# A change to a kernel

A Trainium2 kernel in Tile. Each change is traced through the code before it is run; then its result is given, and at the end why.

## The inputs

From the reference program:

~~~python
D_MODEL = 1024
BATCH = 1
SEQ = 512
DEPTH = 1
CHUNK = 64
LEFT_CHUNKS = 8
BAND = LEFT_CHUNKS + 1
EPS = 1e-5
D_FF = 2816
SSD_HEADS = 16
SSD_HEAD_DIM = 64
SSD_INNER = SSD_HEADS * SSD_HEAD_DIM
SSD_GROUPS = 2
SSD_STATE = 128
CONV_WIDTH = 4
CONV_DIM = SSD_INNER + 2 * SSD_GROUPS * SSD_STATE
ATT_HEADS = 8
ATT_HEAD_DIM = 64
ATT_INNER = ATT_HEADS * ATT_HEAD_DIM
MAX_REL = 256
MIX_WIDTH = SSD_INNER + ATT_INNER
PROJ_DIM = SSD_INNER + CONV_DIM + SSD_HEADS + 3 * ATT_INNER
kernel_name = "hybrid_ssd_chunkattn_macaron_block"
_drawn_inputs = setup_inputs
def setup_inputs(seed: int = 0) -> dict:
    key = jax.random.key(seed)
    ks = jax.random.split(key, 24)
    def nrm(k, shape, scale):
        return jax.random.normal(k, shape, jnp.float32) * scale
    def gain(k, n):
        return 1.0 + nrm(k, (DEPTH, n), 0.02)
    u = jax.random.uniform(ks[10], (DEPTH, SSD_HEADS), jnp.float32)
    dt0 = jnp.exp(u * (np.log(0.1) - np.log(0.001)) + np.log(0.001))
    dt_bias = dt0 + jnp.log(-jnp.expm1(-dt0))
    a_log = jnp.log(jax.random.uniform(ks[11], (DEPTH, SSD_HEADS), jnp.float32, 1.0, 16.0))
    return {
        "x": nrm(ks[0], (BATCH, SEQ, D_MODEL), 1.0),
        "ffn1_norm": gain(ks[1], D_MODEL),
        "ffn1_w_gate": nrm(ks[2], (DEPTH, D_MODEL, D_FF), D_MODEL ** -0.5),
        "ffn1_w_up": nrm(ks[3], (DEPTH, D_MODEL, D_FF), D_MODEL ** -0.5),
        "ffn1_w_down": nrm(ks[4], (DEPTH, D_FF, D_MODEL), D_FF ** -0.5),
        "mix_norm": gain(ks[5], D_MODEL),
        "w_in": nrm(ks[6], (DEPTH, D_MODEL, PROJ_DIM), D_MODEL ** -0.5),
        "conv_w": nrm(ks[7], (DEPTH, CONV_WIDTH, CONV_DIM), CONV_WIDTH ** -0.5),
        "conv_b": nrm(ks[8], (DEPTH, CONV_DIM), 0.02),
        "dt_bias": dt_bias,
        "a_log": a_log,
        "d_skip": 1.0 + nrm(ks[12], (DEPTH, SSD_HEADS), 0.1),
        "ssd_norm": gain(ks[13], SSD_INNER),
        "rel_bias": nrm(ks[14], (DEPTH, ATT_HEADS, 2 * MAX_REL + 1), 0.1),
        "w_out": nrm(ks[15], (DEPTH, MIX_WIDTH, D_MODEL), MIX_WIDTH ** -0.5),
        "ffn2_norm": gain(ks[16], D_MODEL),
        "ffn2_w_gate": nrm(ks[17], (DEPTH, D_MODEL, D_FF), D_MODEL ** -0.5),
        "ffn2_w_up": nrm(ks[18], (DEPTH, D_MODEL, D_FF), D_MODEL ** -0.5),
        "ffn2_w_down": nrm(ks[19], (DEPTH, D_FF, D_MODEL), D_FF ** -0.5),
        "final_norm": 1.0 + nrm(ks[20], (D_MODEL,), 0.02),
    }
def setup_inputs(seed=0):
    import zlib
    import numpy as np
    out = dict(_drawn_inputs(seed))
    spreads = {}
    factors = {'ffn1_norm': 5.128,
     'mix_norm': 2.827,
     'conv_b': 13.781,
     'ssd_norm': 25.174,
     'rel_bias': 24.893,
     'ffn2_norm': 22.628,
     'final_norm': 25.744,
     'd_skip': 36.316}
    for name, (base, spread) in spreads.items():
        noise = np.random.default_rng([zlib.crc32(name.encode()), seed]).standard_normal(out[name].shape)
        drawn = base * np.exp(spread * noise) if base else spread * noise
        out[name] = __import__('jax').numpy.asarray(drawn.astype(out[name].dtype))
    for name, factor in factors.items():
        out[name] = (out[name] * factor).astype(out[name].dtype)
    return out
~~~

## The kernel

This version passes the check below. Parts that the changes do not touch are left out, as marked.

~~~python
from contextlib import ExitStack
import concourse.bass as bass
import concourse.tile as tile
from concourse import mybir
from concourse._compat import with_exitstack
from concourse.masks import make_identity
F32 = mybir.dt.float32
F32R = mybir.dt.float32r
I32 = mybir.dt.int32
AF = mybir.ActivationFunctionType
ALU = mybir.AluOpType
P = 128
SEQ = 512
D = 1024
KD = D // P
DFF = 2816
NF = DFF // P
EPS = 1e-5
NH = 16
HD = 64
AH = 8
NC = SEQ // P
NEG = -3.0e38
# ... lines 24 to 26 left out
NL = 3
C_F1, C_MIX, C_F2, C_FIN, C_SSD = 0, 8, 16, 24, 32
C_CW, C_CB, C_DS, C_DTB, C_AL = 40, 88, 100, 108, 124
NPAR = 140
@with_exitstack
def hybrid_block(ctx: ExitStack, tc, xT, par, wgu1, wd1, win, wdt, wv, wo, rbt, wgu2, wd2, out):
    nc = tc.nc
    V, S, G, T = nc.vector, nc.scalar, nc.gpsimd, nc.tensor
    pool = ctx.enter_context(tc.tile_pool(name="sb", bufs=1))
    psp = ctx.enter_context(tc.tile_pool(name="ps", bufs=1, space=bass.MemoryType.PSUM))
    uid = [0]
    def sb(tag, shape, dt=F32, bufs=1):
        uid[0] += 1
        return pool.tile(shape, dt, tag=tag, name=f"{tag}_{uid[0]}", bufs=bufs)
    def mmps():
        uid[0] += 1
        return psp.tile([P, SEQ], F32, tag="mm", name=f"mm_{uid[0]}", bufs=3)
    def aux():
        uid[0] += 1
        return psp.tile([P, SEQ], F32, tag="aux", name=f"aux_{uid[0]}", bufs=5)
    def f(ap):
        return ap.bitcast(F32)
# ... lines 49 to 62 left out
    cst = sb("s48", [P, 3, P], F32R)
    gt, onl = cst[:, 0], cst[:, 1:3]
    G.affine_select(out=tri, in_=ones, pattern=[[1, P]], base=0, channel_multiplier=-1,
                    compare_op=ALU.is_ge, fill=0.0)
    gtf = sb("fa", [P, P], bufs=3)
    G.affine_select(out=gtf, in_=ones, pattern=[[-1, P]], base=-1, channel_multiplier=1,
                    compare_op=ALU.is_ge, fill=0.0)
# ... lines 70 to 74 left out
    S.copy(out=onl, in_=onf)
    def load(dram, n, c):
        raw = sb("raw", [P, n, c], bufs=4)
        nc.sync.dma_start(out=raw, in_=dram)
        return raw
    def wsplit(src):
        hi = sb("whi", list(src.shape), F32R, bufs=4)
        S.copy(out=hi, in_=src)
        lo = sb("wlo", list(src.shape), F32R, bufs=4)
        V.tensor_tensor(out=lo, in0=src, in1=f(hi), op=ALU.subtract)
        return hi, lo
    class Job:
        def __init__(self, split, *moves):
            self.split, self.moves, self.parts = split, list(moves), None
        def move(self, ahead, force=False):
            while self.moves and (force or ahead <= self.moves[0][0]):
                lead, after, fn = self.moves[0]
                if after and after.parts is None:
                    assert not force
                    return
                fn()
                self.moves.pop(0)
    class Stream:
        def __init__(self):
            self.jobs, self.done, self.used, self.look = [], 0, 0, 3
        def add(self, dram, n, c):
            sub = SEQ // c
            raw = []
            jobs = []
            for a in range(0, n, sub):
                moves = [(5, None, lambda: raw.append(load(dram, n, c)))] if a == 0 else []
                jobs.append(Job(lambda a=a: wsplit(raw[0][:, a:min(n, a + sub)]), *moves))
            self.jobs += jobs
        def get(self):
            i = self.used
            self.used += 1
            while self.done < min(len(self.jobs), i + 1 + self.look):
                job = self.jobs[self.done]
                job.move(0, True)
                job.parts = job.split()
                self.done += 1
            for n in range(self.done, min(len(self.jobs), i + 12)):
                self.jobs[n].move(n - i)
            return self.jobs[i].parts
    ws = Stream()
    def mm3(ps, sh, sl, mh, ml, start, stop, skip=False):
        T.matmul(ps, lhsT=sh, rhs=mh, start=start, stop=False, skip_group_check=skip)
        T.matmul(ps, lhsT=sh, rhs=ml, start=False, stop=False, skip_group_check=skip)
        T.matmul(ps, lhsT=sl, rhs=mh, start=False, stop=stop, skip_group_check=skip)
    def split_act(src, wcol, hi, lo):
        S.activation(out=hi, in_=src, func=AF.Copy, scale=wcol)
        V.scalar_tensor_tensor(out=lo, in0=src, scalar=wcol, in1=f(hi), op0=ALU.mult, op1=ALU.subtract)
    def add_squares(acc, src, first, eng=None):
        if first:
            S.activation(out=acc, in_=src, func=AF.Square)
        else:
            sq = sb("fh", [P, SEQ], bufs=2)
            S.activation(out=sq, in_=src, func=AF.Square)
            (eng or V).tensor_tensor(out=acc, in0=acc, in1=sq, op=ALU.add)
    def rsqrt_tiny(v, n):
        t = sb("rq_t", [P, n], I32)
        V.tensor_scalar(out=t, in0=v.bitcast(I32), scalar1=1, scalar2=None, op0=ALU.logical_shift_right)
        y = sb("rq_y", [P, n], I32)
        V.tensor_scalar(out=y, in0=t, scalar1=-1.0, scalar2=float(0x5F3759DF), op0=ALU.mult, op1=ALU.add)
        yf = y.bitcast(F32)
        for i in range(3):
            q = sb("rq_q", [P, n])
            V.tensor_tensor(out=q, in0=yf, in1=yf, op=ALU.mult)
            r = sb("rq_r", [P, n])
            V.scalar_tensor_tensor(out=r, in0=q, scalar=-0.5, in1=v, op0=ALU.mult, op1=ALU.mult)
            y2 = sb(f"rq_o{i % 2}", [P, n])
            V.scalar_tensor_tensor(out=y2, in0=r, scalar=1.5, in1=yf, op0=ALU.add, op1=ALU.mult)
            yf = y2
        return yf
    def rstd_rows(ps, m, n):
        v = sb("rq_v", [P, m])
        V.tensor_scalar(out=v, in0=ps[:, 0:m], scalar1=1.0 / n, scalar2=EPS, op0=ALU.mult, op1=ALU.add)
        return rsqrt_tiny(v, m)
    def rstd_begin(acc, n):
        ps = aux()
        for t in range(NC):
            T.matmul(ps[:, t:t + 1], lhsT=acc[:, t * P:(t + 1) * P], rhs=ones[:, 0:1], start=True, stop=True)
        r = rstd_rows(ps, NC, n)
        return diag_parts(r, NC, sb("s51", [P, NC, P], F32R), sb("acc", [P, NC, P], F32R)), r
    def diag_parts(r, n, dh, dl):
        W3 = [P, n, P]
        rh = sb("rq_h", [P, n], F32R)
        V.tensor_copy(out=rh, in_=r)
        rl = sb("rq_t", [P, n])
        V.tensor_tensor(out=rl, in0=r, in1=f(rh), op=ALU.subtract)
        for d, c in ((dh, f(rh)), (dl, rl)):
            V.tensor_tensor(out=d, in0=ident.unsqueeze(1).broadcast_to(W3), in1=c.unsqueeze(2).broadcast_to(W3),
                            op=ALU.mult)
        return dh, dl
    def spread(ps, dg):
        for n, d in enumerate(dg):
            T.matmul(ps, lhsT=onesr, rhs=d.rearrange("p a b -> p (a b)"), start=(n == 0), stop=(n == 1))
    def rstd_end(dg):
        pb = aux()
        spread(pb, dg)
        rs = sb("rstd", [P, SEQ], bufs=2)
        S.copy(out=rs, in_=pb)
        return rs
    def xw_pair(k):
        t = sb(f"xw{k}", [P, 2, SEQ], F32R)
        return t[:, 0], t[:, 1]
    def xw_tiles():
        p = [xw_pair(k) for k in range(KD)]
        return [hi for hi, _ in p], [lo for _, lo in p]
    wide = {}
    GROUPS = {22: 8, 36: 4, 40: 4, 44: 4, 52: 4}
    def group(i):
        for g, n in GROUPS.items():
            if g <= i < g + n:
                return g
        return None
    def wide_tile(g, dt=F32R):
        if g not in wide or wide[g][0] != dt:
            wide[g] = dt, sb(f"s{g}", [P, GROUPS[g], SEQ], dt)
        return wide[g][1]
    def slot(i, shape=None, dt=F32R):
        g = group(i)
        if g is not None:
            t = wide_tile(g, dt)[:, i - g]
            if shape:
                t = t[:, 0:shape[1] * shape[2]].rearrange("p (a b) -> p a b", a=shape[1])
            return t
        return sb(f"s{i}", shape or [P, SEQ], dt)
    def xw_slot(k):
        return lambda: xw_pair(k)
    HS = SEQ // 2
    LO, HI = slice(0, HS), slice(HS, SEQ)
    ND = NF // 2
    HSLOT = (22, 26, 36, 44)
    BLOCKS = ((0, 4), (4, 8), (8, 11))
    turn = [0]
    def usplit(src):
        i = turn[0] % 4
        turn[0] += 1
        hi = sb(f"xw{2 * i}", list(src.shape), F32R)
        S.copy(out=hi, in_=src)
        lo = sb(f"xw{2 * i + 1}", list(src.shape), F32R)
        V.tensor_tensor(out=lo, in0=src, in1=f(hi), op=ALU.subtract)
        return hi, lo
    def program(n_last):
        out = [("P", p, d) for p, d in (("A11", 0), ("A21", 0), ("A12", 0), ("P5", 1), ("P1", 1), ("A22", 0), ("P6", 1),
                                        ("P2", 1), ("P7", 1))]
        for d in range(2, ND):
            out += [("P", p, e) for p, e in (("P5", d), ("P1", d), ("P3", d - 1), ("P4", d - 1), ("P6", d), ("P2", d),
                                             ("P7", d))]
            for n in range(2):
                if d == BLOCKS[n][1]:
                    out += [("D", n, o, c) for o in range(KD) for c in range(2)]
        out += [("D", 2, 0, 0), ("P", "P3", ND - 1), ("P", "P4", ND - 1), ("D", 2, 1, 0), ("D", 2, 0, 1), ("D", 2, 1, 1)]
        return out + [("D", 2, o, c) for o in range(2, KD - n_last) for c in range(2)]
    def ffn_weights(wgu, wd, n_last=0):
        bufs, jobs = {}, {}
        def view(d):
            if d not in bufs:
                t = wide_tile((40, 52)[d // 2 % 2], F32)[:, 2 * (d % 2):2 * (d % 2) + 2]
                bufs[d] = t.rearrange("p a (k c) -> p a k c", c=P)
            return bufs[d]
        def plain(key, src):
            def go():
                bufs[key] = sb("raw", [P, 2, 4, P], bufs=4)
                nc.sync.dma_start(out=bufs[key], in_=src)
            return go
        def first(d):
            return lambda: nc.sync.dma_start(out=view(d), in_=wgu[d, 2])
        def more(get, src):
            return lambda: G.dma_start(out=get(), in_=src, accum_op=ALU.add)
        for step in program(n_last):
            if step[0] == "P":
                p, d = step[1:]
                sum_ = lambda d=d: view(d)
                A = wgu[d]
                if p[0] == "A":
                    n = ("A11", "A12", "A21", "A22").index(p)
                    j = Job(lambda p=p: usplit(bufs[p]), (5, None, plain(p, A[n])))
                elif p == "P1":
                    j = Job(lambda d=d: usplit(bufs["g", d]), (5, None, plain(("g", d), A[0])))
                elif p == "P2":
                    j = Job(lambda d=d: usplit(bufs["g2", d]), (4, None, plain(("g2", d), A[1])))
                elif p == "P4":
                    j = Job(lambda d=d: usplit(bufs["u2", d]), (4, None, plain(("u2", d), A[3])))
                elif p == "P5":
                    j = Job(lambda d=d: usplit(view(d)), (10, jobs.get(("P3", d - 4)), first(d)),
                            (7, None, more(sum_, A[3])))
                elif p == "P6":
                    j = Job(lambda d=d: usplit(view(d)), (6, jobs["P5", d], more(sum_, A[0])))
                elif p == "P7":
                    j = Job(lambda d=d: usplit(bufs["g", d]), (6, jobs["P1", d], more(lambda d=d: bufs["g", d], A[2])))
                else:
                    j = Job(lambda d=d: usplit(view(d)), (6, jobs["P6", d], more(sum_, A[1])))
                jobs[p, d] = j
                ws.jobs.append(j)
            else:
                n, o, c = step[1:]
                if c == 0:
                    a, b = 2 * BLOCKS[n][0], 2 * BLOCKS[n][1]
                    at = len(ws.jobs)
                    ws.add(wd[o, :, a:b, :], b - a, P)
                    late = ws.jobs.pop() if (n, o) in ((2, 0), (2, 1)) else None
                    if late:
                        jobs["late", o] = late
                elif ("late", o) in jobs and n == 2:
                    ws.jobs.append(jobs["late", o])
    class XCombos:
        def __init__(self, wcol):
            self.wcol = wcol
            it = iter(list(range(4, 22)) + list(range(30, 36)))
            two = lambda: (slot(next(it)), slot(next(it)))
            self.b1, self.b2, self.t23 = [[two() for _ in range(4)] for _ in range(3)]
            self.xw = wide_tile(22, F32)
        def half(self, t, j):
            return [p[:, (j % 2) * HS:(j % 2 + 1) * HS] for p in t[j // 2]]
        def col(self, k):
            return pt[:, self.wcol + k:self.wcol + k + 1]
        def base(self, src, k):
            split_act(src, self.col(k), *(self.b1 + self.b2)[k])
        def weigh(self, src, k):
            if k < 4:
                S.activation(out=self.xw[:, k], in_=src, func=AF.Copy, scale=self.col(k))
            else:
                V.tensor_scalar(out=self.xw[:, k], in0=src, scalar1=self.col(k), scalar2=None, op0=ALU.mult)
        def sum1(self):
            x1 = self.xw[:, 0:4]
            V.tensor_tensor(out=x1[:, :, LO], in0=x1[:, :, LO], in1=x1[:, :, HI], op=ALU.subtract)
        def sums23(self):
            x1, x2 = self.xw[:, 0:4], self.xw[:, 4:8]
            V.tensor_tensor(out=x1[:, :, HI], in0=x2[:, :, HI], in1=x1[:, :, HI], op=ALU.subtract)
            V.scalar_tensor_tensor(out=x2[:, :, HI], in0=x2[:, :, HI], scalar=-1.0, in1=x1[:, :, LO], op0=ALU.mult,
                                   op1=ALU.subtract)
        def sum4(self):
            x2 = self.xw[:, 4:8]
            V.scalar_tensor_tensor(out=x2[:, :, LO], in0=x2[:, :, HI], scalar=-1.0, in1=x2[:, :, LO], op0=ALU.mult,
                                   op1=ALU.subtract)
        def split(self, d, src):
            S.copy(out=d[0], in_=src)
            V.tensor_tensor(out=d[1], in0=src, in1=f(d[0]), op=ALU.subtract)
        def parts1(self):
            for k in range(4):
                self.split([p[:, HI] for p in self.b1[k]], self.xw[:, k, LO])
        def two(self, dst):
            return [p.rearrange("p (a b) -> p a b", a=2) for p in dst]
        def parts23(self, k):
            self.split(self.two(self.t23[k]), self.xw[:, k::4, HI])
        def parts4(self):
            self.t4 = [(slot(2 * i), slot(2 * i + 1)) for i in range(2)]
            for i in range(2):
                self.split(self.two(self.t4[i]), self.xw[:, 4 + 2 * i:6 + 2 * i, LO])
        def moving(self, p, k):
            if p == "P4":
                return self.half(self.t4, k)
            if p[0] == "A":
                return (self.b1, self.b2)[p in ("A12", "A22")][k]
            t, h = {"P1": (self.b1, LO), "P5": (self.b1, HI), "P2": (self.b2, LO), "P3": (self.b2, HI),
                    "P6": (self.t23, HI), "P7": (self.t23, LO)}[p]
            return [a[:, h] for a in t[k]]
    def ffn(xc, early, after, last=None, n_last=0):
        st = {}
        hh, hl = {}, {}
        rs = []
        early = early(rs)
        def h_tiles(d):
            q = HSLOT[d % 4]
            th, tl = [wide_tile(group(q))[:, i - group(q):i - group(q) + 2] for i in (q, q + 2)]
            for j in range(2):
                hh[2 * d + j], hl[2 * d + j] = th[:, j], tl[:, j]
            return th, tl
        def plain(p):
            if not st:
                st["A1"], st["A2"] = [mmps(), mmps()], [aux(), aux()]
            wh, wl = ws.get()
            for k in range(4):
                for j in range(2):
                    mm3(st["A" + p[1]][j], wh[:, j, k], wl[:, j, k], *xc.moving(p, k), p[2] == "1" and k == 0,
                        p[2] == "2" and k == 3)
        def plain_end():
            th, tl = h_tiles(0)
            for j in range(2):
                a = sb("fa", [P, SEQ], bufs=3)
                V.tensor_tensor(out=a, in0=st["A1"][j], in1=rs[0], op=ALU.mult)
                s = sb("fs", [P, SEQ], bufs=2)
                S.activation(out=s, in_=a, func=AF.Silu)
                V.tensor_tensor(out=s, in0=s, in1=rs[1], op=ALU.mult)
                h = sb("fh", [P, SEQ], bufs=2)
                V.scalar_tensor_tensor(out=h, in0=st["A2"][j], scalar=-1.0, in1=s, op0=ALU.mult, op1=ALU.mult)
                S.copy(out=th[:, j], in_=h)
                V.tensor_tensor(out=tl[:, j], in0=h, in1=f(th[:, j]), op=ALU.subtract)
            del st["A1"], st["A2"]
        def run(p, d):
            if d not in st:
                st[d] = dict(X=mmps(), L=aux(), H=aux(), c=slot(49 + 2 * (d % 2), None, F32))
            e = st[d]
            wh, wl = ws.get()
            ps = e[{"P2": "L", "P5": "H", "P3": "H"}.get(p, "X")]
            for j in range(2):
                for k in range(4):
                    mh, ml = xc.moving(p, k)
                    for n, (sw, m) in enumerate(((wh, mh), (wh, ml), (wl, mh))):
                        T.matmul(ps[:, j * HS:(j + 1) * HS], lhsT=sw[:, j, k], rhs=m,
                                 start=(p in ("P1", "P2", "P5") and j == 0 and k == 0 and n == 0),
                                 stop=(k == 3 and n == 2), skip_group_check=True)
            if p == "P1":
                e["a"] = sb("fa", [P, SEQ], bufs=3)
                S.copy(out=e["a"], in_=ps)
            elif p == "P6":
                e["b"] = sb("fu", [P, SEQ], bufs=2)
                S.copy(out=e["b"], in_=ps)
            elif p == "P7":
                S.copy(out=e["c"], in_=ps)
                V.tensor_tensor(out=e["a"], in0=e["L"], in1=e["a"], op=ALU.add)
                V.tensor_tensor(out=e["c"], in0=e["H"], in1=e["c"], op=ALU.add)
            elif p == "P3":
                V.tensor_tensor(out=e["b"], in0=e["H"], in1=e["b"], op=ALU.add)
                e["s"] = []
                for t, h in (("a", LO), ("b", HI)):
                    g = e[t].rearrange("p (j a) -> p j a", j=2)
                    V.tensor_tensor(out=g, in0=g, in1=rs[0][:, h].unsqueeze(1).broadcast_to([P, 2, HS]), op=ALU.mult)
                    s = sb("fs", [P, SEQ], bufs=2)
                    S.activation(out=s, in_=e[t], func=AF.Silu)
                    s3 = s.rearrange("p (j a) -> p j a", j=2)
                    V.tensor_tensor(out=s3, in0=s3, in1=rs[1][:, h].unsqueeze(1).broadcast_to([P, 2, HS]), op=ALU.mult)
                    e["s"].append(s)
            elif p == "P4":
                th, tl = h_tiles(d)
                for u, s, h in ((ps, e["s"][0], LO), (e["c"], e["s"][1], HI)):
                    t = sb("fh", [P, SEQ], bufs=2)
                    V.tensor_tensor(out=t, in0=u, in1=s, op=ALU.mult)
                    t3 = t.rearrange("p (j a) -> p j a", j=2)
                    S.copy(out=th[:, :, h], in_=t3)
                    V.tensor_tensor(out=tl[:, :, h], in0=t3, in1=f(th[:, :, h]), op=ALU.subtract)
                del st[d]
        def add(o, ps):
            V.tensor_tensor(out=x[:, o], in0=x[:, o], in1=ps, op=ALU.add)
        pss = {}
        for i, step in enumerate(program(n_last)):
            if step[0] == "P":
                if step[1][0] == "A":
                    plain(step[1])
                else:
                    run(*step[1:])
                if next(early, None):
                    plain_end()
                continue
            n, o, c = step[1:]
            if c == 0:
                pss[o] = mmps()
            a, b = 2 * BLOCKS[n][0], 2 * BLOCKS[n][1]
            wh, wl = ws.get()
            for k in range(a + 4 * c, min(a + 4 * c + 4, b)):
                mm3(pss[o], wh[:, (k - a) % 4], wl[:, (k - a) % 4], hh[k], hl[k], k == a, k == b - 1)
            if c == 1:
                add(o, pss[o])
                if n == 2:
                    after(o)
        if last:
            a, b = 2 * BLOCKS[2][0], 2 * BLOCKS[2][1]
            last([hh[k] for k in range(a, b)], [hl[k] for k in range(a, b)])
    x2, accs = [], []
    def after1(o):
        if o == 0:
            x2.extend(xw_tiles())
            accs.append(sb("acc", [P, SEQ]))
        split_act(x[:, o], pt[:, C_MIX + o:C_MIX + o + 1], x2[0][o], x2[1][o])
        add_squares(accs[0], x[:, o], o == 0)
    ffn_weights(wgu1, wd1)
    raw0 = sb("raw", [P, 2, 4, P], bufs=4)
    for n in range(2):
        nc.sync.dma_start(out=x[:, 2 * n], in_=xT[:, 2 * n])
        nc.sync.dma_start(out=raw0[:, :, 2 * n:2 * n + 2], in_=wgu1[0, 0, :, :, 2 * n:2 * n + 2])
        nc.sync.dma_start(out=x[:, 2 * n + 1], in_=xT[:, 2 * n + 1])
    ws.jobs[1].move(0, True)
    nc.sync.dma_start(out=x[:, 4:6], in_=xT[:, 4:6])
    ws.jobs[2].move(0, True)
    nc.sync.dma_start(out=x[:, 6:8], in_=xT[:, 6:8])
    S.dma_start(out=dtw, in_=wdt)
    dwb = sb("s50", [P, 2, KD, 32], F32R)
    dw, dw0 = dwb[:, 0], dwb[:, 1]
    G.memset(f(dw0), 0.0)
    xc1 = XCombos(C_F1)
    def first_unit():
        turn[0] = 1
        hi, lo = [sb(f"xw{i}", [P, 2, 4, P], F32R) for i in range(2)]
        for n in range(2):
            xc1.base(x[:, 2 * n], 2 * n)
            k = slice(2 * n, 2 * n + 2)
            S.copy(out=hi[:, :, k], in_=raw0[:, :, k])
            V.tensor_tensor(out=lo[:, :, k], in0=raw0[:, :, k], in1=f(hi[:, :, k]), op=ALU.subtract)
            xc1.base(x[:, 2 * n + 1], 2 * n + 1)
        return hi, lo
    ws.jobs[0] = Job(first_unit)
    def rstd_both(rs, dg):
        pb = aux()
        spread(pb, dg)
        for scale in (1.0, -0.5):
            r = sb("rstd", [P, SEQ], bufs=2)
            S.activation(out=r, in_=pb, func=AF.Copy, scale=scale)
            rs.append(r)
    def early(xc, rs, acc, squares):
        for k in range(KD):
            xc.weigh(x[:, k], k)
        xc.sum1()
        ws.look = max(ws.look, 2)
        yield
        xc.parts1()
        squares(range(0, 4))
        ws.look = 3
        yield
        xc.sums23()
        for k in range(4):
            xc.parts23(k)
        squares(range(4, KD))
        yield
        dg, _ = rstd_begin(acc, D)
        yield
        xc.sum4()
        yield
        rstd_both(rs, dg)
        yield True
        xc.parts4()
        yield
    def early1(rs):
        for k in range(4, 8):
            xc1.base(x[:, k], k)
        yield
        acc = sb("acc", [P, SEQ])
        yield from early(xc1, rs, acc, lambda ks: [add_squares(acc, x[:, k], k == 0, G) for k in ks])
        S.copy(out=dw[:, :, 0:16], in_=dtw)
        S.copy(out=dw0[:, :, 0:16], in_=dtw)
        V.tensor_tensor(out=dw[:, :, 16:32], in0=dtw, in1=f(dw[:, :, 0:16]), op=ALU.subtract)
        yield
    ws.look = 1
    ffn(xc1, early1, after1)
    xh, xl = x2
    ZT, XT, BT, CT, QT, KT = 0, 8, 16, 18, 20, 24
    order = []
    for g in range(2):
        order += [BT + g, CT + g] + [XT + 4 * g + i for i in range(4)]
    for t in FILL1 + FILL2:
        order += ['v'] if t == 'v' else [ZT + int(t[1])] if t[0] == 'z' else [QT + int(t[1]), KT + int(t[1])]
    for t in order:
        if t == 'v':
            for i in range(4):
                ws.add(wv[:, 2 * i:2 * i + 2, :], 2, SEQ)
        else:
            ws.add(win[t], KD, P)
    for o in range(KD):
        ws.add(wo[o, :, 0:8, :], 8, P)
    for o in range(0, KD, 2):
        ws.add(wo[o:o + 2, :, 8:12, :].rearrange("o p k c -> p o k c"), 2, 4 * P)
    def proj_gen(ah, al, done):
        ps = mmps()
        for k in range(KD):
            if k % 4 == 0:
                wh, wl = ws.get()
            mm3(ps, wh[:, k % 4], wl[:, k % 4], ah[k], al[k], k == 0, k == KD - 1)
            if k % 2 == 1 and k < KD - 1:
                yield
        done(ps)
        yield
    def conv(ci, dst, ps):
        u = sb("fa", [P, SEQ], bufs=3)
        V.tensor_tensor(out=u, in0=ps, in1=rs, op=ALU.mult)
        y = sb("fs", [P, SEQ], bufs=2)
        def cw(j):
            return pt[:, C_CW + 12 * j + ci:C_CW + 12 * j + ci + 1]
# ... lines 543 to 549 left out
    def bc(g):
        tiles = [slot(8 + 4 * g + i, None, F32) for i in range(2)]
        gens = [proj_gen(xh, xl, lambda ps, i=i: conv(8 + 2 * i + g, tiles[i], ps)) for i in range(2)]
        for i in (0, 0, 0, 1, 1, 1, 0, 1):
            next(gens[i], None)
            yield
        bf.append(tiles[0])
        cf.append(tiles[1])
# ... lines 558 to 561 left out
        th = slot(10 + 4 * g, [P, NC - 1, P], F32)
# ... lines 563 to 569 left out
        V.tensor_tensor(out=t, in0=pa.rearrange("p (c l) -> p c l", c=NC),
                        in1=tri.unsqueeze(1).broadcast_to([P, NC, P]), op=ALU.mult)
        cbm.append(t)
    Y = [slot(i, None, F32) for i in range(8)]
    def gate(i, ps):
        a = sb("fa", [P, SEQ], bufs=3)
        V.tensor_tensor(out=a, in0=ps, in1=rs, op=ALU.mult)
        z = sb("fs", [P, SEQ], bufs=2)
        S.activation(out=z, in_=a, func=AF.Silu)
        V.tensor_tensor(out=Y[i], in0=Y[i], in1=z, op=ALU.mult)
        add_squares(acc3, Y[i], i == 0)
# ... lines 581 to 599 left out
        V.tensor_tensor(out=xd.rearrange("p (h d) -> p h d", h=8), in0=pa.rearrange("p (h d) -> p h d", h=8),
                        in1=dt[:, c, heads].unsqueeze(2).broadcast_to([P, 8, HD]), op=ALU.mult)
# ... lines 602 to 605 left out
    def ssd_mask(st):
# ... lines 607 to 609 left out
        for q in range(2):
# ... lines 611 to 614 left out
            E = slot(40 + q, None, F32)
# ... lines 616 to 650 left out
        py = aux()
# ... lines 652 to 697 left out
        V.scalar_tensor_tensor(out=a, in0=ps, scalar=(-(HD ** -0.5), 1.0)[n], in1=rs, op0=ALU.mult, op1=ALU.mult)
# ... lines 699 to 716 left out
    def qk_gen(j):
        for n in range(2):
            yield from proj_gen(xh, xl, lambda ps: do_qk(j, n, ps))
    def fill_by(names):
        for t in names:
            if t == 'v':
                yield from do_v()
            elif t[0] == 'z':
                yield from proj_gen(xh, xl, lambda ps: gate(int(t[1]), ps))
            else:
                yield from qk_gen(int(t[1]))
    def fill1():
        yield from bc(1)
        for i in range(4, 8):
            yield from proj_gen(xh, xl, lambda ps: conv(i, Y[i], ps))
        yield from fill_by(FILL1)
    class Filler:
        def __init__(self, gen, total, slots):
            self.gen, self.rate, self.due = gen, total / slots, 0.0
        def __call__(self):
            self.due += self.rate
            while self.due >= 0.5:
                self.due -= 1.0
                next(self.gen, None)
# ... lines 741 to 745 left out
    for _ in range(3):
        next(bc0)
    dg, r = rstd_begin(accs[0], D)
    rcol = sb("rcol", [P, NC])
    V.tensor_copy(out=rcol, in_=r)
    for _ in range(3):
        next(bc0)
    rs = rstd_end(dg)
    acc3 = sb("acc", [P, SEQ])
    dtr = slot(44, None, F32)
    V.tensor_tensor(out=dtr[0:32], in0=ps[0:32], in1=rs[0:32], op=ALU.mult)
# ... lines 757 to 763 left out
    V.tensor_tensor(out=v0, in0=pa4[:, :, 0:16], in1=pt[:, C_DTB:C_DTB + 16].unsqueeze(1).broadcast_to(W4), op=ALU.add)
    vv = dtt[:, 1]
    V.tensor_tensor(out=vv, in0=v0, in1=pa4[:, :, 16:32], op=ALU.add)
    ab = dtt[:, 2]
    V.scalar_tensor_tensor(out=ab, in0=vv, scalar=-1.0, in1=vv, op0=ALU.mult, op1=ALU.max)
# ... lines 769 to 771 left out
    V.tensor_scalar(out=d2, in0=e, scalar1=2.0, scalar2=None, op0=ALU.add)
    r2 = dtt[:, 5]
    V.reciprocal(out=r2, in_=d2)
    zr = dtt[:, 6]
    V.tensor_tensor(out=zr, in0=e, in1=r2, op=ALU.mult)
    z2 = dtt[:, 7]
    V.tensor_tensor(out=z2, in0=zr, in1=zr, op=ALU.mult)
    hs = sb("dt8", W4)
    V.tensor_scalar(out=hs, in0=z2, scalar1=2.0 / 17.0, scalar2=None, op0=ALU.mult)
    for n in (15, 13, 11, 9, 7, 5, 3):
        V.scalar_tensor_tensor(out=hs, in0=hs, scalar=2.0 / n, in1=z2, op0=ALU.add, op1=ALU.mult)
    lp = dtt[:, 2]
    V.scalar_tensor_tensor(out=lp, in0=hs, scalar=2.0, in1=zr, op0=ALU.add, op1=ALU.mult)
    dt = sb("dt9", W4)
    V.scalar_tensor_tensor(out=dt, in0=vv, scalar=0.0, in1=lp, op0=ALU.max, op1=ALU.add)
# ... lines 787 to 789 left out
    V.scalar_tensor_tensor(out=dtA, in0=dt, scalar=-1.0, in1=ea.unsqueeze(1).broadcast_to(W4), op0=ALU.mult, op1=ALU.mult)
    dah = sb("dt11", W4, F32R)
    V.tensor_copy(out=dah, in_=dtA)
    dal = sb("dt12", W4, F32R)
    V.tensor_tensor(out=dal, in0=dtA, in1=f(dah), op=ALU.subtract)
    cd = sb("dt13", W4)
    dout = sb("dt14", W4)
    for _ in bc0:
        pass
    for i in range(4):
        for _ in proj_gen(xh, xl, lambda ps: conv(i, Y[i], ps)):
# ... lines 801 to 829 left out
    for _ in fill.gen:
        pass
    ath, atl = [], []
    def bias_tile(hd):
        traw = sb("fu", [P, SEQ], bufs=2)
        S.dma_start(out=traw, in_=rbt[hd])
        tb = sb("fh", [P, SEQ], bufs=2)
        G.tensor_scalar(out=tb, in0=traw, scalar1=-1.0, scalar2=None, op0=ALU.mult)
        G.memset(tb[0:HD, SEQ - HD:SEQ], -NEG)
        return tb
# ... lines 840 to 850 left out
        V.tensor_tensor_reduce(out=sc[:, 0:w], in0=psx[:, 0:w], in1=st["tb"][:, SEQ - w:SEQ], scale=1.0,
                               scalar=3.0e38, op0=ALU.add, op1=ALU.min, accum_out=mn)
# ... lines 853 to 856 left out
        V.reciprocal(out=ri, in_=sm)
        V.tensor_scalar(out=pr[:, 0:w], in0=pr[:, 0:w], scalar1=ri, scalar2=None, op0=ALU.mult)
# ... lines 859 to 865 left out
        for n, (t, src) in enumerate(((wide_tile(36), None), (wide_tile(40), wide_tile(36)))):
# ... lines 867 to 887 left out
        V.tensor_tensor(out=t[rows], in0=po[rows], in1=t[rows], op=ALU.add)
        S.copy(out=ath[j][rows], in_=t[rows])
        V.tensor_tensor(out=atl[j][rows], in0=t[rows], in1=f(ath[j][rows]), op=ALU.subtract)
    def fill2():
        dg, _ = rstd_begin(acc3, D)
        gh, gl = [], []
        total = 8 * len(FILL2)
        for n, _ in enumerate(fill_by(FILL2)):
# ... lines 896 to 902 left out
            yield
        def done(o, ps):
            t = sb("fa", [P, SEQ], bufs=3)
            V.tensor_tensor(out=t, in0=ps, in1=rs3, op=ALU.mult)
            V.tensor_tensor(out=x[:, o], in0=x[:, o], in1=t, op=ALU.add)
        for o in range(KD):
            yield from proj_gen(gh, gl, lambda ps: done(o, ps))
    steps = [dict(hd=hd, i=i) for hd in range(AH) for i in (3, 2, 1, 0)]
    fill = Filler(fill2(), RATE2, 2 * len(steps))
    LAG, VLAG = 2, 1
    for n in range(len(steps) + LAG + VLAG):
        if n < len(steps):
            st = steps[n]
            st["tb"] = bias_tile(st["hd"]) if st["i"] == 3 else steps[n - 1]["tb"]
            att_scores(st)
        m = n - LAG - VLAG
        if m >= 0 and steps[m]["i"] == 0:
            att_values(steps[m]["hd"])
        m = n - LAG
        if 0 <= m < len(steps):
            att_transpose(steps[m])
            fill()
        fill()
    for _ in fill.gen:
        pass
    ffn_weights(wgu2, wd2, NL)
    xc3 = XCombos(C_F2)
    accs.append(sb("acc", [P, SEQ]))
    for o in range(KD):
        wh, wl = ws.get()
        ps = mmps()
        for k in range(4):
            a = slice(k * P, (k + 1) * P)
            mm3(ps, wh[:, 0, a], wl[:, 0, a], ath[k], atl[k], k == 0, k == 3)
        V.tensor_tensor(out=x[:, o], in0=x[:, o], in1=ps, op=ALU.add)
        xc3.base(x[:, o], o)
        add_squares(accs[1], x[:, o], o == 0, G)
    def early2(rs):
        yield
        yield from early(xc3, rs, accs[1], lambda ks: None)
    def after2(o):
        if o == 0:
            accs.append(sb("acc", [P, SEQ]))
        add_squares(accs[2], x[:, o], o == 0)
        S.activation(out=x[:, o], in_=x[:, o], func=AF.Copy, scale=pt[:, C_FIN + o:C_FIN + o + 1])
        if o == 0:
            S.activation(out=sb("rq_o0", [P, 1]), in_=ones[:, 0:1], func=AF.Sqrt)
    def last2(hh, hl):
        n_k = len(hh)
        a = 2 * BLOCKS[2][0]
        wt = []
        for n, o in enumerate(range(KD - NL, KD)):
            raw = load(wd2[o, :, a:a + n_k, :], n_k, P)
            hi, lo = [sb(f"xw{i}", [P, n_k, P], F32R) for i in (2 * n, 2 * n + 1)]
            S.copy(out=hi, in_=raw)
            V.tensor_tensor(out=lo, in0=raw, in1=f(hi), op=ALU.subtract)
            wt.append((hi, lo))
        H = SEQ // 2
        sq = sb("fh", [P, SEQ], bufs=2)
        for half in range(2):
            ts_ = slice(half * H, half * H + H)
            for n, o in enumerate(range(KD - NL, KD)):
                ps = mmps()
                hi, lo = wt[n]
# ... lines 967 to 990 left out
            V.scalar_tensor_tensor(out=r, in0=q, scalar=-0.5, in1=v, op0=ALU.mult, op1=ALU.mult)
            rs = sb("rq_o0", [P, 2])
            V.scalar_tensor_tensor(out=rs, in0=r, scalar=1.5, in1=y, op0=ALU.add, op1=ALU.mult)
            dg = sb("fa", [P, 2, P], bufs=3)
            V.tensor_tensor(out=dg, in0=ident.unsqueeze(1).broadcast_to([P, 2, P]),
                            in1=rs.unsqueeze(2).broadcast_to([P, 2, P]), op=ALU.mult)
            pb = aux()
            T.matmul(pb[:, 0:H], lhsT=ones, rhs=dg.rearrange("p a b -> p (a b)"), start=True, stop=True)
            for k0, k1 in ((0, 3), (3, 6), (6, 8)):
                V.tensor_tensor(out=x[:, k0:k1, ts_], in0=x[:, k0:k1, ts_],
                                in1=pb[:, 0:H].unsqueeze(1).broadcast_to([P, k1 - k0, H]), op=ALU.mult)
                (nc.sync if k0 != 3 else S).dma_start(out=out[:, k0:k1, ts_], in_=x[:, k0:k1, ts_])
    ffn(xc3, early2, after2, last=last2, n_last=NL)
def _layout(i):
    import numpy as np
    g = {k: np.asarray(v) for k, v in i.items()}
    a = {}
    def tiles(w):
        K, M = w.shape
        return np.ascontiguousarray(w.reshape(K // P, P, M // P, P).transpose(2, 1, 0, 3))
    def cols(v):
        return v.reshape(-1, P).T
    a["xT"] = np.ascontiguousarray(g["x"][0].T.reshape(KD, P, SEQ).transpose(1, 0, 2))
    rep = lambda v: np.broadcast_to(v[None, :], (P, v.shape[0]))
    a["par"] = np.ascontiguousarray(np.concatenate(
        [cols(g["ffn1_norm"][0]), cols(g["mix_norm"][0]), cols(g["ffn2_norm"][0]), cols(g["final_norm"]),
         cols(g["ssd_norm"][0])] + [cols(g["conv_w"][0, j]) for j in range(4)] +
        [cols(g["conv_b"][0]), cols(np.repeat(g["d_skip"][0], HD)), rep(g["dt_bias"][0]), rep(g["a_log"][0])], axis=1))
    for n in (1, 2):
        a[f"wgu{n}"] = np.ascontiguousarray(np.concatenate(
            [tiles(g[f"ffn{n}_w_{w}"][0]).reshape(NF // 2, 2, P, 2, 4, P).transpose(0, 3, 2, 1, 4, 5)
             for w in ("gate", "up")], axis=1))
        a[f"wd{n}"] = tiles(g[f"ffn{n}_w_down"][0])
    w = g["w_in"][0]
    a["win"] = tiles(np.concatenate([w[:, 0:2560], w[:, 2576:3600]], axis=1))
    a["wdt"] = np.ascontiguousarray(w[:, 2560:2576].reshape(KD, P, 16).transpose(1, 0, 2))
    a["wv"] = np.ascontiguousarray(w[:, 3600:4112].reshape(KD, P, SEQ).transpose(1, 0, 2))
    a["wo"] = tiles(g["w_out"][0])
    rel = np.clip(np.arange(P)[:, None] + 384 - np.arange(SEQ)[None, :], -256, 256) + 256
    a["rbt"] = np.ascontiguousarray(g["rel_bias"][0][:, rel])
    return a
_ORDER = ["xT", "par", "wgu1", "wd1", "win", "wdt", "wv", "wo", "rbt", "wgu2", "wd2"]
def kernel(**inputs):
# ... lines 1034 to 1040 left out
    args = [nc.dram_tensor(n, arrays[n].shape, _mybir.dt.from_np(arrays[n].dtype), kind="ExternalInput").ap()
            for n in _ORDER]
    args.append(nc.dram_tensor("outT", (P, KD, SEQ), F32, kind="ExternalOutput").ap())
# ... lines 1044 to 1049 left out
~~~

## The check

Each version is built for the chip and then run in the instruction-level simulator with its race detector on. The run must end, and the outputs must be finite and agree with the reference within bounds. A version can fail by a data race, a semaphore race, a deadlock, NaN or inf, wrong values, a read of memory that it has not written, or a refusal by the build. The simulator fills memory that was never written with NaN and refuses most reads of bytes that still belong to an earlier tile. Tile gives a tile its slot at its first write; tiles of one tag take their slots in the order in which the code first writes them, while other ready work may be reordered; a deadlock over slots is found when the kernel is built.

## Change 1, to the kernel above

~~~diff
--- before.py
+++ after.py
@@ -124,13 +124,13 @@
     def split_act(src, wcol, hi, lo):
         S.activation(out=hi, in_=src, func=AF.Copy, scale=wcol)
         V.scalar_tensor_tensor(out=lo, in0=src, scalar=wcol, in1=f(hi), op0=ALU.mult, op1=ALU.subtract)
-    def add_squares(acc, src, first, eng=None):
+    def add_squares(acc, src, first):
         if first:
             S.activation(out=acc, in_=src, func=AF.Square)
         else:
             sq = sb("fh", [P, SEQ], bufs=2)
             S.activation(out=sq, in_=src, func=AF.Square)
-            (eng or V).tensor_tensor(out=acc, in0=acc, in1=sq, op=ALU.add)
+            V.tensor_tensor(out=acc, in0=acc, in1=sq, op=ALU.add)
     def rsqrt_tiny(v, n):
         t = sb("rq_t", [P, n], I32)
         V.tensor_scalar(out=t, in0=v.bitcast(I32), scalar1=1, scalar2=None, op0=ALU.logical_shift_right)
@@ -216,10 +216,14 @@
         lo = sb(f"xw{2 * i + 1}", list(src.shape), F32R)
         V.tensor_tensor(out=lo, in0=src, in1=f(hi), op=ALU.subtract)
         return hi, lo
-    def program(n_last):
-        out = [("P", p, d) for p, d in (("A11", 0), ("A21", 0), ("A12", 0), ("P5", 1), ("P1", 1), ("A22", 0), ("P6", 1),
-                                        ("P2", 1), ("P7", 1))]
-        for d in range(2, ND):
+    def program(plain, n_last):
+        if plain == 1:
+            out = [("A11", 0), ("A21", 0), ("A12", 0), ("P1", 1), ("P5", 1), ("A22", 0), ("P6", 1), ("P2", 1), ("P7", 1)]
+        else:
+            out = [(a, d) for d in range(plain) for a in ("A11", "A21", "A12", "A22")]
+            out += [(p, plain) for p in ("P5", "P1", "P6", "P2", "P7")]
+        out = [("P", p, d) for p, d in out]
+        for d in range(plain + 1, ND):
             out += [("P", p, e) for p, e in (("P5", d), ("P1", d), ("P3", d - 1), ("P4", d - 1), ("P6", d), ("P2", d),
                                              ("P7", d))]
             for n in range(2):
@@ -227,14 +231,14 @@
                     out += [("D", n, o, c) for o in range(KD) for c in range(2)]
         out += [("D", 2, 0, 0), ("P", "P3", ND - 1), ("P", "P4", ND - 1), ("D", 2, 1, 0), ("D", 2, 0, 1), ("D", 2, 1, 1)]
         return out + [("D", 2, o, c) for o in range(2, KD - n_last) for c in range(2)]
-    def ffn_weights(wgu, wd, n_last=0):
+    def ffn_weights(wgu, wd, plain, n_last=0):
         bufs, jobs = {}, {}
         def view(d):
             if d not in bufs:
                 t = wide_tile((40, 52)[d // 2 % 2], F32)[:, 2 * (d % 2):2 * (d % 2) + 2]
                 bufs[d] = t.rearrange("p a (k c) -> p a k c", c=P)
             return bufs[d]
-        def plain(key, src):
+        def whole(key, src):
             def go():
                 bufs[key] = sb("raw", [P, 2, 4, P], bufs=4)
                 nc.sync.dma_start(out=bufs[key], in_=src)
@@ -243,22 +247,22 @@
             return lambda: nc.sync.dma_start(out=view(d), in_=wgu[d, 2])
         def more(get, src):
             return lambda: G.dma_start(out=get(), in_=src, accum_op=ALU.add)
-        for step in program(n_last):
+        for step in program(plain, n_last):
             if step[0] == "P":
                 p, d = step[1:]
                 sum_ = lambda d=d: view(d)
                 A = wgu[d]
                 if p[0] == "A":
                     n = ("A11", "A12", "A21", "A22").index(p)
-                    j = Job(lambda p=p: usplit(bufs[p]), (5, None, plain(p, A[n])))
+                    j = Job(lambda k=(p, d): usplit(bufs[k]), (6, None, whole((p, d), A[n])))
                 elif p == "P1":
-                    j = Job(lambda d=d: usplit(bufs["g", d]), (5, None, plain(("g", d), A[0])))
+                    j = Job(lambda d=d: usplit(bufs["g", d]), (6, None, whole(("g", d), A[0])))
                 elif p == "P2":
-                    j = Job(lambda d=d: usplit(bufs["g2", d]), (4, None, plain(("g2", d), A[1])))
+                    j = Job(lambda d=d: usplit(bufs["g2", d]), (5, None, whole(("g2", d), A[1])))
                 elif p == "P4":
-                    j = Job(lambda d=d: usplit(bufs["u2", d]), (4, None, plain(("u2", d), A[3])))
+                    j = Job(lambda d=d: usplit(bufs["u2", d]), (5, None, whole(("u2", d), A[3])))
                 elif p == "P5":
-                    j = Job(lambda d=d: usplit(view(d)), (10, jobs.get(("P3", d - 4)), first(d)),
+                    j = Job(lambda d=d: usplit(view(d)), (9, jobs.get(("P3", d - 4)), first(d)),
                             (7, None, more(sum_, A[3])))
                 elif p == "P6":
                     j = Job(lambda d=d: usplit(view(d)), (6, jobs["P5", d], more(sum_, A[0])))
@@ -331,7 +335,7 @@
             t, h = {"P1": (self.b1, LO), "P5": (self.b1, HI), "P2": (self.b2, LO), "P3": (self.b2, HI),
                     "P6": (self.t23, HI), "P7": (self.t23, LO)}[p]
             return [a[:, h] for a in t[k]]
-    def ffn(xc, early, after, last=None, n_last=0):
+    def ffn(xc, n_plain, early, after, last=None, n_last=0):
         st = {}
         hh, hl = {}, {}
         rs = []
@@ -342,27 +346,29 @@
             for j in range(2):
                 hh[2 * d + j], hl[2 * d + j] = th[:, j], tl[:, j]
             return th, tl
-        def plain(p):
-            if not st:
-                st["A1"], st["A2"] = [mmps(), mmps()], [aux(), aux()]
+        def plain(p, d):
+            if p == "A11":
+                st["A1", d] = [mmps(), aux() if d else mmps()]
+            elif p == "A21":
+                st["A2", d] = [mmps(), mmps()] if d else [aux(), aux()]
             wh, wl = ws.get()
             for k in range(4):
                 for j in range(2):
-                    mm3(st["A" + p[1]][j], wh[:, j, k], wl[:, j, k], *xc.moving(p, k), p[2] == "1" and k == 0,
+                    mm3(st["A" + p[1], d][j], wh[:, j, k], wl[:, j, k], *xc.moving(p, k), p[2] == "1" and k == 0,
                         p[2] == "2" and k == 3)
-        def plain_end():
-            th, tl = h_tiles(0)
+        def plain_end(d):
+            th, tl = h_tiles(d)
             for j in range(2):
                 a = sb("fa", [P, SEQ], bufs=3)
-                V.tensor_tensor(out=a, in0=st["A1"][j], in1=rs[0], op=ALU.mult)
+                V.tensor_tensor(out=a, in0=st["A1", d][j], in1=rs[0], op=ALU.mult)
                 s = sb("fs", [P, SEQ], bufs=2)
                 S.activation(out=s, in_=a, func=AF.Silu)
                 V.tensor_tensor(out=s, in0=s, in1=rs[1], op=ALU.mult)
                 h = sb("fh", [P, SEQ], bufs=2)
-                V.scalar_tensor_tensor(out=h, in0=st["A2"][j], scalar=-1.0, in1=s, op0=ALU.mult, op1=ALU.mult)
+                V.scalar_tensor_tensor(out=h, in0=st["A2", d][j], scalar=-1.0, in1=s, op0=ALU.mult, op1=ALU.mult)
                 S.copy(out=th[:, j], in_=h)
                 V.tensor_tensor(out=tl[:, j], in0=h, in1=f(th[:, j]), op=ALU.subtract)
-            del st["A1"], st["A2"]
+            del st["A1", d], st["A2", d]
         def run(p, d):
             if d not in st:
                 st[d] = dict(X=mmps(), L=aux(), H=aux(), c=slot(49 + 2 * (d % 2), None, F32))
@@ -409,14 +415,15 @@
         def add(o, ps):
             V.tensor_tensor(out=x[:, o], in0=x[:, o], in1=ps, op=ALU.add)
         pss = {}
-        for i, step in enumerate(program(n_last)):
+        for i, step in enumerate(program(n_plain, n_last)):
             if step[0] == "P":
                 if step[1][0] == "A":
-                    plain(step[1])
+                    plain(*step[1:])
                 else:
                     run(*step[1:])
-                if next(early, None):
-                    plain_end()
+                done = next(early, None)
+                if done is not None:
+                    plain_end(done)
                 continue
             n, o, c = step[1:]
             if c == 0:
@@ -439,7 +446,7 @@
             accs.append(sb("acc", [P, SEQ]))
         split_act(x[:, o], pt[:, C_MIX + o:C_MIX + o + 1], x2[0][o], x2[1][o])
         add_squares(accs[0], x[:, o], o == 0)
-    ffn_weights(wgu1, wd1)
+    ffn_weights(wgu1, wd1, 2)
     raw0 = sb("raw", [P, 2, 4, P], bufs=4)
     for n in range(2):
         nc.sync.dma_start(out=x[:, 2 * n], in_=xT[:, 2 * n])
@@ -472,41 +479,41 @@
             r = sb("rstd", [P, SEQ], bufs=2)
             S.activation(out=r, in_=pb, func=AF.Copy, scale=scale)
             rs.append(r)
-    def early(xc, rs, acc, squares):
-        for k in range(KD):
-            xc.weigh(x[:, k], k)
-        xc.sum1()
-        ws.look = max(ws.look, 2)
-        yield
-        xc.parts1()
-        squares(range(0, 4))
-        ws.look = 3
-        yield
-        xc.sums23()
-        for k in range(4):
-            xc.parts23(k)
-        squares(range(4, KD))
-        yield
-        dg, _ = rstd_begin(acc, D)
-        yield
-        xc.sum4()
-        yield
-        rstd_both(rs, dg)
-        yield True
-        xc.parts4()
-        yield
     def early1(rs):
         for k in range(4, 8):
             xc1.base(x[:, k], k)
         yield
         acc = sb("acc", [P, SEQ])
-        yield from early(xc1, rs, acc, lambda ks: [add_squares(acc, x[:, k], k == 0, G) for k in ks])
+        for k in range(KD):
+            add_squares(acc, x[:, k], k == 0)
+        ws.look = 2
+        yield
+        dg, _ = rstd_begin(acc, D)
+        ws.look = 3
+        yield
+        rstd_both(rs, dg)
+        yield 0
+        for k in range(KD):
+            xc1.weigh(x[:, k], k)
+        yield
+        xc1.sum1()
+        xc1.parts1()
+        yield
+        xc1.sums23()
+        yield
+        yield 1
+        for k in range(4):
+            xc1.parts23(k)
+        xc1.sum4()
+        yield
+        xc1.parts4()
+        yield
         S.copy(out=dw[:, :, 0:16], in_=dtw)
         S.copy(out=dw0[:, :, 0:16], in_=dtw)
         V.tensor_tensor(out=dw[:, :, 16:32], in0=dtw, in1=f(dw[:, :, 0:16]), op=ALU.subtract)
         yield
     ws.look = 1
-    ffn(xc1, early1, after1)
+    ffn(xc1, 2, early1, after1)
     xh, xl = x2
     ZT, XT, BT, CT, QT, KT = 0, 8, 16, 18, 20, 24
     order = []
@@ -925,7 +932,7 @@
         fill()
     for _ in fill.gen:
         pass
-    ffn_weights(wgu2, wd2, NL)
+    ffn_weights(wgu2, wd2, 1, NL)
     xc3 = XCombos(C_F2)
     accs.append(sb("acc", [P, SEQ]))
     for o in range(KD):
@@ -936,10 +943,26 @@
             mm3(ps, wh[:, 0, a], wl[:, 0, a], ath[k], atl[k], k == 0, k == 3)
         V.tensor_tensor(out=x[:, o], in0=x[:, o], in1=ps, op=ALU.add)
         xc3.base(x[:, o], o)
-        add_squares(accs[1], x[:, o], o == 0, G)
+        add_squares(accs[1], x[:, o], o == 0)
     def early2(rs):
-        yield
-        yield from early(xc3, rs, accs[1], lambda ks: None)
+        for k in range(KD):
+            xc3.weigh(x[:, k], k)
+        yield
+        xc3.sum1()
+        dg, _ = rstd_begin(accs[1], D)
+        yield
+        xc3.parts1()
+        rstd_both(rs, dg)
+        yield
+        xc3.sums23()
+        yield
+        for k in range(4):
+            xc3.parts23(k)
+        yield
+        xc3.sum4()
+        yield 0
+        xc3.parts4()
+        yield
     def after2(o):
         if o == 0:
             accs.append(sb("acc", [P, SEQ]))
@@ -1000,7 +1023,7 @@
                 V.tensor_tensor(out=x[:, k0:k1, ts_], in0=x[:, k0:k1, ts_],
                                 in1=pb[:, 0:H].unsqueeze(1).broadcast_to([P, k1 - k0, H]), op=ALU.mult)
                 (nc.sync if k0 != 3 else S).dma_start(out=out[:, k0:k1, ts_], in_=x[:, k0:k1, ts_])
-    ffn(xc3, early2, after2, last=last2, n_last=NL)
+    ffn(xc3, 1, early2, after2, last=last2, n_last=NL)
 def _layout(i):
     import numpy as np
     g = {k: np.asarray(v) for k, v in i.items()}
~~~

### Trace

1. The hunks in order.
   - `add_squares` loses `eng`, so the add is always on VectorE (tag "fh").
   - `program(plain, n_last)`: `plain` blocks run unsplit. For `plain == 1` the order of P1 and P5 swaps.
   - `ffn_weights` keys raw buffers by `(p, d)`; leads move by one (tag "raw", 4 buffers).
   - `ffn` takes `n_plain`. `plain(p, d)` uses mm/aux banks per d, and `plain_end(d)` writes the h tiles for d.
   - The first block now calls `ffn_weights(wgu1, wd1, 2)` and `ffn(xc1, 2, ...)`.
   - The shared `early` is removed. `early1` does squares, rstd, `yield 0`, then weigh, sums, parts, `yield 1` (tags acc, s51, rstd, s22).
   - The second block passes 1, its squares move to VectorE, and `early2` is written out.

2. Program order for `plain = 2`. Steps 0-3 are A11, A21, A12, A22 for d=0. Steps 4-7 are the same for d=1. Then come P5, P1, P6, P2, P7 at d=2, and the loop runs d=3..10. At d=4, `d == BLOCKS[0][1]` appends the D steps of block 0. Generator and consumer both call `program` with equal arguments (2, 0), so `ws.get()` stays aligned. `first_unit` still replaces job 0 (A11, 0), and jobs 1 and 2 are A21 and A12 of d=0, whose forced moves have `after` None.

3. Weight buffers. Do the P5 buffers collide? `view(2)` is s52 part 0:2, `view(3)` s52 part 2:4, `view(4)` s40 part 0:2, `view(5)` s40 part 2:4, and `view(6)` returns to s52 behind `("P3", 2)`. P6 waits on P5's `parts`, and P7 on P1's. Forced moves come in job order, so `assert not force` meets non-None parts. The new key `(p, d)` is written by `whole((p, d), ...)` and read by `bufs[k]` with `k=(p, d)` bound as a default. It closes there.

4. PSUM banks. For d=0, A1 takes 2 mm and A2 takes 2 aux. `rstd_begin` and `rstd_both` take one aux each. For d=1, A1 takes 1 mm and 1 aux, which makes 3 mm and at most 5 aux. A21 of d=1 takes 2 mm, which need `plain_end(0)` to free its two; that call follows step 3 in the code and needs only `rs` and the finished A22. X at d=2 needs a bank freed by `plain_end(1)`, which reads only d=1 sums and `rs`. These counts introduce no cycle.

5. Generator against steps, first block. After step 0: base 4..7. After step 1: squares. After step 2: `rstd_begin`. After step 3: `rstd_both`, then `yield 0`, so `plain_end(0)`. After step 4: `weigh` for all eight k. After step 5: `sum1`, `parts1`. After step 6: `sums23`. After step 7: `yield 1`, so `plain_end(1)`. After step 8 (P5 of d=2): `parts23`, `sum4`. After step 9: `parts4`.
   Does `parts1` overwrite `b1` HI too early? It writes `b1[k]` HI after A21 of d=1 (step 5), the last whole-`b1` reader; A12 and A22 use `b2`. P5 then reads HI at step 8 and P6 reads `t23` at step 10. As values, the sequence is right. `done is not None` handles the yielded 0.

6. Slots of s22. `XCombos.__init__` does `self.xw = wide_tile(22, F32)`, an object of tag s22 with one buffer. It is not written there, and `base` writes only `b1` and `b2`. The first write of `xw` is in `weigh`.
   `plain_end(0)` calls `h_tiles(0)`: q = HSLOT[0] = 22, then `wide_tile(group(q))` with dt F32R. Since `wide[g][0] != dt`, a second tile of tag s22 is made, [128, 8, 512], sharing the one slot. `S.copy(out=th[:, j], in_=h)` is its first write.

7. Which of the two tiles is written first? By step 5, `plain_end(0)` runs after step 3 and `weigh` after step 4. Previously `weigh` ran after step 1 and `plain_end` at the later `yield True`, so `xw` took the slot first; only `parts4` lay behind that, and it depended on nothing in the h tile. Here the order of first writes is reversed: the h tile takes the s22 slot and `xw` queues behind it.

8. When is the h tile released? `wide[22]` now holds the F32R tile, so `h_tiles(1)` (q=26, group 22), `h_tiles(4)`, `h_tiles(5)`, `h_tiles(8)` and `h_tiles(9)` all return views of that same tile. It is read by `mm3(pss[o], ..., hh[k], hl[k], ...)` in the D steps of all three blocks, block 2 (d = 8, 9, 10) included.

9. Can those reads occur without `xw`? The values of `hh[16]` come from `run("P4", 8)`, whose inputs are products of `moving("P5", k)` and the others: `b1` HI written by `parts1` from `self.xw[:, k, LO]`, and `t23` from `self.xw[:, k::4, HI]`. Even block 0 needs d=2 and d=3, which are split. So the h tile's last writes and reads depend on `parts1`, which depends on `weigh`, which waits for the slot the h tile holds. This is a data cycle; reordering ready work cannot break it, because no ready instruction releases the slot.

10. Could `xw` obtain the slot from its earlier tile call? No: a slot is given at the first write, and tiles of one tag are first written in code order. Could `xw` be the very same tile as h? No: the F32 and F32R entries differ in `wide_tile`.

11. Second block. `early2` weighs after step 0, and `plain_end(0)` comes at `yield 0` after A22 (step 5), so `xw` is written first there. `parts4` after it is free of h, and `parts1` after step 2 precedes P5 at step 4. `XCombos(C_F2)` makes a fresh F32 tile because `wide[22]` is F32R. No fault shows there.

12. VectorE squares: `acc` and `sq` are SBUF float32 operands, legal on VectorE. The left-out bodies (the att_, ssd_, conv, do_ and fill2 parts) lie after the first block and do not decide this.

13. Weighing: the slot cycle on s22 in the first feed-forward is fixed by the code order and by the data, on every schedule, and it is met while slots are given at build. Values and banks otherwise follow. The forecast is a deadlock found by the build.

Verdict before the run: it deadlocks (chance of passing: 4 in 100).

### Result

The version deadlocked.

~~~text
DeadlockException: Deadlock detected!
Tile s50_859_5088 (needed by I-5092, InstMemset from kernel.py::719) is waiting for a slot of tag 's50' of pool 'sb' (bufs=1); all of that tag's slots are held by s50_15_110.
Tile s48_919_5378 (needed by I-5381, InstMemset from kernel.py::719) is waiting for a slot of tag 's48' of pool 'sb' (bufs=1); all of that tag's slots are held by s48_9_86.
Tile s52_860_5089 (needed by I-5096, InstMemset from kernel.py::719) is waiting for a slot of tag 's52' of pool 'sb' (bufs=1); all of that tag's slots are held by s52_51_165.
Tile s22_40_136 (needed by I-415, InstActivation from kernel.py::301) is waiting for a slot of tag 's22' of pool 'sb' (bufs=1); all of that tag's slots are held by s22_94_365.
Tile xw0_127_586 (needed by I-587, InstTensorCopy from kernel.py::215) is waiting for a slot of tag 'xw0' of pool 'sb' (bufs=1); all of that tag's slots are held by xw0_107_425.
Tile xw4_137_658 (needed by I-659, InstTensorCopy from kernel.py::215) is waiting for a slot of tag 'xw4' of pool 'sb' (bufs=1); all of that tag's slots are held by xw4_112_497.
Tile xw6_141_691 (needed by I-692, InstTensorCopy from kernel.py::215) is waiting for a slot of tag 'xw6' of pool 'sb' (bufs=1); all of that tag's slots are held by xw6_124_547.
Tile raw_155_792 (needed by I-793, InstDMACopy from kernel.py::244) is waiting for a slot of tag 'raw' of pool 'sb' (bufs=4); all of that tag's slots are held by raw_126_551, raw_139_662, raw_149_730, raw_90_332.
Tile xw2_150_758 (needed by I-759, InstTensorCopy from kernel.py::215) is waiting for a slot of tag 'xw2' of pool 'sb' (bufs=1); all of that tag's slots are held by xw2_134_625.
If the tiles on a line above must be live at the same time, raise bufs= for their tag or give some of them another tag.
  line 1067, in kernel: with _tile.TileContext(nc) as tc:
~~~

## Trying a fix

Steps 6 to 9 found this fault. The message's s22_40_136, wanted by I-415, an InstActivation at kernel.py::301, is `xw` at its first `weigh`. The holder s22_94_365 is the h tile of `plain_end(0)`. `weigh` must precede `yield 0`, while `parts1` stays behind A21 of d=1.

~~~diff
--- before.py
+++ after.py
@@ -493,7 +493,7 @@
         yield
         rstd_both(rs, dg)
-        yield 0
         for k in range(KD):
             xc1.weigh(x[:, k], k)
+        yield 0
         yield
         xc1.sum1()
~~~

`xw` now takes s22 first, and `parts4`, its last reader, needs nothing from h. Until then the two products of `plain_end(0)` fill both "fh" buffers, but its PSUM banks are already read, so A21 of d=1 and then `parts1` proceed. `plain_end(1)` waits for "fh" with two mm banks held; the third serves X of d=2. The chief remaining risk is a fault the deadlock hid, perhaps in the changed weight leads. Chance of passing: 85 in 100.

The patched version passed the check.

The run confirms that taking s22 for `xw` before `plain_end(0)` removes the deadlock, and that no second fault shows in the check; it was not run on a chip. The patch cures the fault. It keeps both unsplit blocks but gives up an overlap: `weigh` is traced ahead of `plain_end(0)`, and the h tiles of d = 0 and 1 cannot be written until `parts4` has read `xw`. The second block already weighs before its `yield 0` and needs no mending.

## Why change 1 failed

The rule that decides the case is Tile's: a tile gets its slot at its first write, in code order within a tag, so naming `self.xw` in `XCombos.__init__` reserves nothing. Before the change, `weigh` was traced after the second step and `plain_end` only at the later `yield True`. `xw` therefore held the one `s22` buffer first, and no read of it needed an h tile.

On a chip. The build stops while the instructions are being ordered, so no program exists and nothing reaches a chip.

The trace in hindsight. Steps 6 to 9 decided it and hold: two tiles under `s22`, the reversed first writes, and a holder whose later contents need `xw`. The result settles that reordering does not save the build.

Step 11's claim that `wide[22]` is F32R when `XCombos(C_F2)` runs leans partly on left-out lines between the two feed-forwards. Its conclusion, no fault in the second block, is borne out by the patched version, which passed with that block unchanged. The trace did not foresee the message's other waits, on `raw`, the `xw` tags, `s48`, `s50` and `s52`, which likely follow from the one on `s22`. It named no second fault, and the run showed none.

To carry over. When a change moves the first write of a tile past another tile of the same one-buffer tag, list the first writes in code order. Then check whether the new holder's last use depends on the tile now waiting.
